# A change to a kernel

A Trainium2 kernel in raw Bass. Each change is traced through the code before it is run; then its result is given, and at the end why.

## The inputs

From the reference program:

~~~python
D_MODEL = 1024
BATCH = 1
SEQ = 256
DEPTH = 1
CHUNK = 64
Q_BLOCK = 128
MEM_LEN = 256
EPS = 1e-6
MLA_HEADS = 4
MLA_Q_RANK = 256
MLA_KV_RANK = 128
MLA_NOPE = 64
MLA_ROPE = 32
MLA_V = 128
ROPE_THETA = 10000.0
FOX_HEADS = 4
FOX_DIM = 64
CHK_HEADS = 4
CHK_DIM = 64
CHK_LEFT = 8
BAND = (CHK_LEFT + 1) * CHUNK
REL_MAX = 128
REL_SIZE = (CHUNK - 1) + REL_MAX + 1
A_WIDTH = MLA_HEADS * MLA_V
B_WIDTH = FOX_HEADS * FOX_DIM
C_WIDTH = CHK_HEADS * CHK_DIM
MIX_WIDTH = A_WIDTH + B_WIDTH + C_WIDTH
IN_SIZES = (MLA_Q_RANK, MLA_KV_RANK, MLA_ROPE,
            B_WIDTH, B_WIDTH, B_WIDTH, FOX_HEADS,
            C_WIDTH, C_WIDTH, C_WIDTH)
IN_WIDTH = sum(IN_SIZES)
IN_SPLIT_POINTS = tuple(int(v) for v in np.cumsum(IN_SIZES)[:-1])
CROSS_HEADS = 4
CROSS_DIM = 128
CROSS_WIDTH = CROSS_HEADS * CROSS_DIM
FFN_HIDDEN = ((-(-(8 * D_MODEL) // 3) + 255) // 256) * 256
DEPTH_2 = 2
N_EVEN = (DEPTH_2 + 1) // 2
N_ODD = DEPTH_2 // 2
GM_GROUPS = 4
GM_CH = D_MODEL // 8
def setup_inputs(seed=0):
    out = dict(first_inputs(seed))
    for name, value in second_inputs(seed + 1).items():
        if name != "x":
            out[name + "_2"] = value
    return out
def setup_inputs(seed=0):
    import zlib
    import numpy as np
    out = dict(_drawn_inputs(seed))
    spreads = {}
    factors = {'norm_cross': 8.0,
     'norm_mem': 6.01,
     'norm_mix_2': 5.898,
     'norm_ffn_2': 38.6,
     'ev_g_v_2': 41.723,
     'ev_b_s_2': 30.842,
     'ev_pool_scale_2': 22.169,
     'od_lam_q1_2': 64.0,
     'od_lam_k1_2': 64.0,
     'od_lam_q2_2': 131.375,
     'od_lam_k2_2': 7.397,
     'od_g_sub_2': 200.0,
     'final_norm_2': 22.5,
     'norm_ffn': 5.046}
    for name, (base, spread) in spreads.items():
        noise = np.random.default_rng([zlib.crc32(name.encode()), seed]).standard_normal(out[name].shape)
        drawn = base * np.exp(spread * noise) if base else spread * noise
        out[name] = jnp.asarray(drawn.astype(out[name].dtype))
    for name, factor in factors.items():
        out[name] = (out[name] * factor).astype(out[name].dtype)
    return out
~~~

## The kernel

This version passes the check below. Parts that the changes do not touch are left out, as marked.

~~~python
from contextlib import ExitStack
import numpy as np
import concourse.bass as bass
from concourse import mybir
P = 128
D = 1024
KT = D // P
T = 256
NB = T // P
EPS = 1e-6
NEG = -1e30
MLA_H, NOPE, ROPE, MLA_V = 4, 64, 32, 128
# ... lines 13 to 29 left out
AX = mybir.AxisListType.X
# ... lines 31 to 82 left out
def program(nc, d, out):
    ctx = ExitStack()
    with ctx:
# ... lines 86 to 88 left out
        def sem(name):
            if name not in sems:
                sems[name] = ctx.enter_context(nc.semaphore(name))
            return sems[name]
# ... lines 93 to 104 left out
        X = sb("X", NB * D)[:, :].rearrange("p (b n) -> p b n", b=NB)
        cols = sb("cols", NCOLS)
        ident = sb("ident", P)[:, :]
        iota = sb("iota", P)[:, :]
        MOD = sb("MOD", 96)
# ... lines 110 to 114 left out
        ps = ctx.enter_context(nc.psum_tensor("ps", [P, 8, 512], F32))
# ... lines 116 to 126 left out
        def bc(a, n):
            return a.unsqueeze(2).to_broadcast([a.shape[0], a.shape[1], n])
        def r3(a, n):
            return a.rearrange("p (a b) -> p a b", a=n)
# ... lines 131 to 133 left out
        one = Region()
# ... lines 135 to 138 left out
        relb = one.take(2 * 4 * T).rearrange("p (b h k) -> p b h k", b=2, h=4)
# ... lines 140 to 180 left out
        two = Region()
# ... lines 182 to 242 left out
        mx = r3(sb("mx", 16)[:, :], 4)
        sums = r3(sb("sums", 16)[:, :], 4)
# ... lines 245 to 251 left out
        def norm(src, dst, segs, junk=None):
            return dict(src=src, dst=dst, segs=segs, junk=junk or dst)
        whole = [(0, D)]
        NORMS = {
# ... lines 256 to 260 left out
            "cross": norm(lambda b: X[:, b, :], lambda b: HN[:, b, :], whole),
# ... lines 262 to 270 left out
        at = 0
        for k, (name, n) in enumerate(NORMS.items()):
            n["no"], n["col"] = k, at
# ... lines 274 to 284 left out
        PAIRED = (0, 2, 1, 3)
        def unit_of(kind, b, g=0):
            u = dict(kind=kind, b=b)
            if kind == "mla":
                u["qk"] = [[(mq_t[0:QK, h, b * P:(b + 1) * P], mk_t[0:QK, h, :])] for h in range(4)]
                u["v"] = lambda kb, h: mkv[:, kb, h * 192 + 64:(h + 1) * 192]
                u["scale"], u["dv"], u["mask"] = float(QK) ** -0.5, 128, chunked
                u["out"] = ymix[:, b, 0:512]
            elif kind == "fox":
                u["qk"] = []
# ... lines 295 to 301 stand in the diff
                u["v"] = lambda kb, m: pc[:, kb, PAIRED[m] * 64:(PAIRED[m] + 1) * 64]
                u["scale"], u["dv"], u["mask"] = 0.125, 64, causal
                u["out"] = ymix[:, b, 512:768]
            elif kind == "chk":
                u["qk"] = []
                for h in PAIRED:
                    q = slice(64 * (h % 2), 64 * (h % 2) + 64)
                    u["qk"].append([(cqk[q, h // 2, b * P:(b + 1) * P], cqk[q, 2 + h // 2, :])])
                u["v"] = lambda kb, m: pe_[:, kb, PAIRED[m] * 64:(PAIRED[m] + 1) * 64]
                u["scale"], u["dv"], u["mask"] = 0.125, 64, "rel"
                u["out"] = ymix[:, b, 768:1024]
            elif kind == "cross":
                u["qk"] = [[(cross_q[:, h, b * P:(b + 1) * P], cross_k[:, h, :])] for h in range(4)]
                u["v"] = lambda kb, h: cross_v[:, kb, h * P:(h + 1) * P]
                u["scale"], u["dv"], u["mask"] = float(P) ** -0.5, 128, None
                u["out"] = cross_o[:, b, :]
            else:
                u["qk"] = []
                for i in range(4):
                    h, q = 2 * g + i % 2, slice(64 * (i // 2), 64 * (i // 2) + 64)
                    u["qk"].append([(dq_t[q, h, b * P:(b + 1) * P], dk_t[q, h, :])])
                u["v"] = lambda kb, i: proj[:, kb, 2048 + (2 * g + i % 2) * P:2048 + (2 * g + i % 2 + 1) * P]
                u["scale"], u["dv"], u["mask"] = 0.125, 128, causal_3
# ... lines 325 to 330 left out
            if i == 0 and high_0 is None:
                return None
            if i == 0:
                return r3(act_parts_r[:, high_0:high_0 + SLOT], KT), r3(act_parts_r[:, low_0:low_0 + SLOT], KT)
            return r3(parts_r[:, 0:SLOT], KT), r3(weights_low((stage, 1)), KT)
        ATT = {"self": [unit_of(k, b) for k in ("mla", "fox", "chk") for b in range(NB)],
               "cross": [unit_of("cross", b) for b in range(NB)],
               "diff": [unit_of("diff", b, g) for b in range(NB) for g in range(4)]}
        n = 0
# ... lines 340 to 345 stand in the diff
        tile_no = {}
        chunk_no = {name: i for i, name in enumerate(STREAM)}
        released = {}
        HT_PARTS = {"mix": 4, "mem": 8, "ffn": 12, "od": 16}
        def weights(name):
            s = chunk_no[name] % SLOTS
            return ring[:, s * SLOT:s * SLOT + SIZE.get(name, SLOT)]
        def weights_low(name):
            s = chunk_no[name] % SLOTS
# ... lines 355 to 361 left out
        def tile(name):
            return ps[:, tile_no[name] % 8, :]
        def wait_tile(eng, name):
            i = tile_no[name]
            eng.wait_ge(sem(f"filled{i % 8}"), i // 8 + 1)
            return tile(name)
        def drained(ins, name):
            ins.then_inc(sem(f"drained{tile_no[name] % 8}"), 1)
        def wait_drained(eng, name):
            i = tile_no[name]
# ... lines 372 to 397 left out
        def _(pe):
            def claim(name):
                i = len(tile_no)
                tile_no[name] = i
# ... lines 402 to 404 left out
            def publish(ins, name):
                ins.then_inc(sem(f"filled{tile_no[name] % 8}"), 1)
                return sem(f"filled{tile_no[name] % 8}"), tile_no[name] // 8 + 1
# ... lines 408 to 411 left out
            def parts(name, nk=KT):
                pe.wait_ge(sem("weights_low"), split_no[name] + 1)
                return r3(weights_high(name), nk), r3(weights_low(name), nk)
            def turned_in_parts(name, ht_ready=None, x=ht_parts, to=None, tiles=(0, 1)):
                w = parts(name)
                to = name if to is None else to
                for i in tiles:
# ... lines 419 to 421 left out
                    for j in range(2):
                        for k in range(KT):
                            if ht_ready is not None and i == tiles[0] and j == k % 2 == 0:
                                pe.wait_ge(sem("ht_parts"), ht_ready + k // 2 + 1)
                            c = slice(i * 256 + j * P, i * 256 + (j + 1) * P)
# ... lines 427 to 438 left out
            def rows(chunk, name, src, w, n, nk=KT, norm=None, ready=None):
                for b in range(NB):
                    t = claim((name, b))
                    for k in range(nk):
# ... lines 443 to 446 left out
                        mm = pe.matmul(t[:, 0:n], src[:, k, b * P:(b + 1) * P], w[:, k, :],
                                       start=(k == 0), stop=(k == nk - 1))
                    released[chunk] = publish(mm, (name, b))
            def rows_pair(stage, turns):
                norm_ = PAIRS[stage][0]
                at_ = PAIR_NO[stage]
                for i, b in ((0, 0), (1, 0), (0, 1), (1, 1)):
# ... lines 454 to 460 left out
                    c = slice(b * P, (b + 1) * P)
# ... lines 462 to 484 left out
            def fill(t, name):
                for _ in range(FILLERS.get(name, 0)):
                    pe.matmul(t[:, 0:P], ident, iota, start=True, stop=True)
            def turn(norm, nk=KT):
                for b in range(NB):
                    turn_block(norm, b, nk)
            def turn_block(norm, b, nk=KT):
                n = NORMS[norm]
                for i in range(0, nk, 4):
                    t = claim((norm, b, i))
                    if i == 0:
                        fill(t, (norm, b))
                        pe.wait_ge(sem("normed"), NB * n["no"] + b + 1)
                    for k in range(i, min(i + 4, nk)):
                        mm = pe.transpose(t[:, (k - i) * P:(k - i + 1) * P], n["dst"](b)[:, k * P:(k + 1) * P], ident)
                    publish(mm, (norm, b, i))
            def turned_block(tile_, chunk, name, w, b, js=range(2), norm=None):
                c = slice(b * P, (b + 1) * P)
# ... lines 503 to 518 left out
                turned_block(t[0], chunk, (name, 0), parts_of[0], 1, norm=norm)
                turned_block(t[1], chunk, (name, 1), parts_of[1], 1)
            def first_turn(norm):
                return lambda b, k: turn_block(norm, 0) if (b, k) == (1, 6) else None
            def turn_heads(name, src, width, heads):
                for b in range(NB):
                    for i in range(0, heads, 4):
                        t = claim((name, b, i))
                        for h in range(i, i + 4):
                            mm = pe.transpose(t[0:width, (h - i) * P:(h - i + 1) * P],
# ... lines 529 to 560 stand in the diff
                scores(units[1])
                for i, u in enumerate(units):
                    turn_probs(u)
                    if i + 2 < len(units):
                        scores(units[i + 2])
                    if i:
                        values(units[i - 1])
                values(units[-1])
            def spread(name, diag, n=8):
                pe.wait_ge(sem("diag"), SPREADS[name] + 1)
# ... lines 571 to 611 left out
            rows_pair("wo", {(0, 0, 3): ("y", 1), (1, 1, 4): ("cross", 0)})
            wait_weights(pe, ("wcq",))
            turned_by_block("cross", ("wcq",), "wcq")
            pe.wait_ge(sem("stored"), STORED["wcq"])
            attention(ATT["cross"])
# ... lines 617 to 640 left out
            for c in range(6):
# ... lines 642 to 644 left out
                nk = 4 if c < 5 else 2
                w = parts(name, nk)
                pe.wait_ge(sem("act_ready"), (4 * c + nk) // 2)
                order = [(k, b) for k in range(nk) for b in range(NB)] if c < 5 else [(k, b) for b in range(NB) for k in range(nk)]
# ... lines 649 to 658 left out
            def experts(l):
# ... lines 660 to 667 left out
                def queries_in_parts(h):
# ... lines 669 to 672 left out
                    for i in range(2):
                        c = slice(i * P, (i + 1) * P)
# ... lines 675 to 698 left out
                for bank in range(8):
                    pe.wait_ge(sem(f"drained{bank}"), (len(tile_no) - 1 - bank) // 8 + 1)
# ... lines 701 to 714 left out
                for b in range(NB):
                    t = claim((f"slots_{l}", b))
                    for a in range(3):
                        mm = pe.transpose(t[:, a * P:(a + 1) * P], chosen[:, a, b, :], ident)
                    publish(mm, (f"slots_{l}", b))
                for bank in range(8):
                    pe.wait_ge(sem(f"drained{bank}"), (len(tile_no) - 1 - bank) // 8 + 1)
# ... lines 722 to 740 left out
                def expert_scores(j, ready):
                    pe.wait_ge(sem("expert_u"), ready)
                    t = ps[:, 4 + j % 2, :]
                    for k in range(KT):
                        c = slice(k * P, (k + 1) * P)
                        pe.matmul(r3(t, 2), exp_uh[:, j % 2, c], ht_both[:, :, k, :], start=(k == 0), stop=False)
                    for k in range(KT):
                        c = slice(k * P, (k + 1) * P)
                        mm = pe.matmul(t[:, 0:T], exp_ul[:, j % E_SLOTS, c], ht_high[:, k, :], start=False, stop=(k == KT - 1))
                    mm.then_inc(sem("expert_scored"), 1)
                def expert_values(j, ready, first=False, last=False, low=None):
# ... lines 752 to 754 left out
                    for b in range(NB):
                        for half in range(2):
                            t, c = slice(b * P, (b + 1) * P), slice(half * 512, (half + 1) * 512)
# ... lines 758 to 848 left out
        def _(act):
            own = [0]
            def step(ins):
                own[0] += 1
                ins.then_inc(sem("act_steps"), 1)
            def settle():
                act.wait_ge(sem("act_steps"), own[0])
            def root(name, x=None, arrived=None, between=lambda: None):
                n = NORMS[name]
                ns = len(n["segs"])
                for b in range(NB):
# ... lines 860 to 866 left out
                    for i, (lo, hi) in enumerate(n["segs"]):
                        step(act.activation(n["junk"](b)[:, lo:hi], n["src"](b)[:, lo:hi], ACT.Square, accum_out=ss[:, c + i:c + i + 1]))
                    settle()
                    for i, j, width in widths(n["segs"]):
                        ins = act.activation(rms[:, c + i:c + j], ss[:, c + i:c + j], ACT.Sqrt, bias=vec[:, 58:59] if name == "sub" else eps,
                                             scale=1.0 / width)
# ... lines 873 to 879 left out
            def gain_second(name, b, g, shift):
                t = wait_tile(act, (name, b, 4))
                for k in range(4, KT):
                    ins = act.activation(HT[:, k, b * P:(b + 1) * P], t[:, (k - 4) * P:(k - 3) * P], ACT.Identity,
                                         bias=shift[:, k:k + 1], scale=g[:, k:k + 1])
# ... lines 885 to 891 left out
            def stored(name):
                last = name_of_last[0]
                i = tile_no[last]
# ... lines 895 to 897 left out
            def put(dst, name, func=ACT.Copy, src=None):
                store(dst, name, func, src)
                name_of_last[0] = name
# ... lines 901 to 910 left out
            def pair_high(stage, i, half):
                k = slice(4 * half, 4 * half + 4)
                wait_weights(act, (stage, i))
                act.activation(pair_parts(stage, i)[0][:, k], r3(weights((stage, i)), KT)[:, k], ACT.Copy).then_inc(sem(f"pair_high_{i}"), 1)
            def pair_tokens_high(stage, b):
                for i in (0, 4):
                    wait_drained(act, (PAIRS[stage][0], b, i))
                c = slice(b * P, (b + 1) * P)
                act.activation(ht_parts[0][:, :, c], HT[:, :, c], ACT.Copy).then_inc(sem("pair_ht_high"), 1)
# ... lines 920 to 932 stand in the diff
                soft(units[0])
                for i, u in enumerate(units):
                    if i + 1 < len(units):
                        soft(units[i + 1])
                    put_probs(u)
                    behind(i)
            act.wait_ge(sem("made"), 3)
            load_table(ACT.Sqrt)
            root("mix", arrived="x_loaded")
# ... lines 942 to 946 left out
            for b in range(NB):
                put(pa[:, b, :], (("win", 0), b), src=lambda t: t[:, 0:416])
            i = tile_no[(("win", 0), 1)]
            act.wait_ge(sem(f"drained{i % 8}"), i // 8 + 1)
            root("lat")
            for i in range(2):
                put(fqk[:, 2 * i:2 * i + 2].rearrange("p a t -> p (a t)"), (("win", 1), i))
            high_part(("win", 3))
            for b in range(NB):
                put(pc[:, b, :], (("win", 2), b), src=lambda t: t[:, 0:260])
            stored("pc")
            high_part(("win", 4))
            for i in range(2):
                put(cqk[:, 2 * i:2 * i + 2].rearrange("p a t -> p (a t)"), (("win", 3), i))
            high_part(("ck",))
            for b in range(NB):
                put(pe_[:, b, :], (("win", 4), b), src=lambda t: t[:, 0:256])
            stored("win")
            for b in range(NB):
                put(mq[:, b, :], ("mq", b), src=lambda t: t[:, 0:384])
            for half in range(2):
                for b in range(NB):
                    put(mkv[:, b, half * 384:(half + 1) * 384], ("mkv", half, b), src=lambda t: t[:, 0:384])
            stored("mla")
            high_part(("cv",))
            for i in range(2):
                put(cross_k[:, 2 * i:2 * i + 2].rearrange("p a t -> p (a t)"), ("ck", i))
            act.wait_ge(sem("forget_in"), 1)
            step(act.activation(fz[:, 2], fz[:, 1], ACT.Exp))
            settle()
            act.activation(fz[:, 3], fz[:, 2], ACT.Ln, bias=unit).then_inc(sem("forget_ln"), 1)
            load_table(ACT.Exp)
            for name, dst in (("mq_t", mq_t), ("mk_t", mk_t)):
                for b in range(NB):
                    put(dst[0:QK, :, b * P:(b + 1) * P], (name, b, 0), src=lambda t: r3(t[0:QK, :], 4))
                    i = tile_no[(name, b, 0)]
                    act.wait_ge(sem(f"drained{i % 8}"), i // 8 + 1)
                    act.sem_inc(sem("heads_turned"), 1)
            for b in range(NB):
                put(cross_v[:, b, :], ("cv", b))
            stored("cv")
            y = NORMS["y"]
            def y_square(u):
                i, b = u["no"] // NB, u["b"]
                lo, hi = y["segs"][i]
                wait_drained(act, ("o", u["no"]))
                c = y["col"] + 3 * b + i
                step(act.activation(HN[:, b, lo:hi], ymix[:, b, lo:hi], ACT.Square, accum_out=ss[:, c:c + 1]))
            attention(ATT["self"], lambda i: y_square(ATT["self"][i - 2]) if i >= 2 else None)
            load_table(ACT.Sqrt)
            for b in range(NB):
# ... lines 998 to 1000 left out
                step(act.activation(rms[:, c:c + 1], ss[:, c:c + 1], ACT.Sqrt, bias=eps, scale=1.0 / 512))
                act.activation(rms[:, c + 1:c + 3], ss[:, c + 1:c + 3], ACT.Sqrt, bias=eps, scale=1.0 / 256).then_inc(sem("rooted"), 1)
# ... lines 1003 to 1005 left out
            act.wait_ge(sem("normed"), NB * y["no"] + NB)
# ... lines 1007 to 1010 left out
            root("cross", "wo")
# ... lines 1012 to 1014 left out
            load_table(ACT.Exp)
            for i in range(2):
                put(cross_q[:, 2 * i:2 * i + 2].rearrange("p a t -> p (a t)"), ("wcq", i))
            stored("wcq")
            attention(ATT["cross"])
            load_table(ACT.Sqrt)
            for b in range(NB):
                put(cross_t[:, :, b * P:(b + 1) * P], ("cross_t", b, 0), src=lambda t: r3(t, 4))
                i = tile_no[("cross_t", b, 0)]
# ... lines 1024 to 1027 left out
            for i in range(FT // 2):
                if i >= 2:
                    act.wait_ge(sem("act_ready"), i - 1)
                put(silu_g[:, i % 2], (("gu", i), 0), ACT.Silu)
                t = tile_no[(("gu", i), 0)]
# ... lines 1033 to 1039 left out
            for b in range(NB):
# ... lines 1041 to 1044 left out
                step(act.activation(HN[:, b, :], X[:, b, :], ACT.Square, accum_out=ss[:, end + b:end + b + 1]))
# ... lines 1046 to 1049 left out
                act.activation(HN[:, b, :], x_rows[:, b, :], ACT.Square, accum_out=ss[:, mix + b:mix + b + 1]).then_inc(sem("end_squares"), 1)
# ... lines 1051 to 1054 left out
            def sub_squares(b):
                act.wait_ge(sem("y_ready"), 2 + b)
                for i, (lo, hi) in enumerate(sub["segs"]):
                    c = sub["col"] + 8 * b + i
                    step(act.activation(HN[:, b, lo:hi], do[:, b, lo:hi], ACT.Square, accum_out=ss[:, c:c + 1]))
            def sub_root(b):
                c = slice(sub["col"] + 8 * b, sub["col"] + 8 * b + 8)
                settle()
                act.activation(rms[:, c], ss[:, c], ACT.Sqrt, bias=vec[:, 58:59], scale=1.0 / P).then_inc(sem("rooted"), 1)
            def experts(l):
# ... lines 1065 to 1067 left out
                def put_queries(h):
                    put(pq_t[:, 2 * h:2 * h + 2].rearrange("p a t -> p (a t)"), ((("pq", l, h // 2), h % 2), 0))
                    stored(f"pq_{l}_{h}")
                def put_scores(h):
                    put(sc[:, 2 * h:2 * h + 2].rearrange("p s b n -> p (s b n)"), (f"sc_{l}", h))
# ... lines 1073 to 1081 left out
                for q in range(4):
                    k = slice(2 * q, 2 * q + 2)
# ... lines 1084 to 1102 left out
                act.activation(chosen_h[:, 2], fin_v.rearrange("p (h b) k -> p h b k", b=NB), ACT.Exp).then_inc(sem("gate_exp"), 1)
# ... lines 1104 to 1127 left out
                def expert(j, turn=None):
                    def at_(n, each=1):
                        return n if turn is None else turn * (STEP * each) + n
                    def arrived(kind, n):
                        count = 16 * (l * len(range(n % E_SLOTS, TILES, E_SLOTS)) + n // E_SLOTS + 1) if kind == "v" else \
                            16 * (l * LATE // E_SLOTS + (n - EARLY) // E_SLOTS + 1)
                        act.wait_ge(sem(f"expert_{kind}{n % E_SLOTS}_arrived"), count if turn is None else turn * (16 * STEP // E_SLOTS) + count)
# ... lines 1135 to 1153 left out
            for i in range(2):
                put(ug_t[:, 2 * i:2 * i + 2].rearrange("p a t -> p (a t)"), (("ev", 0), i), ACT.Gelu)
            for b in range(NB):
                put(vg[:, b, :], (("ev", 1), b), ACT.Gelu)
# ... lines 1158 to 1160 left out
            act.activation(bn.rearrange("p (b n) -> p b n", b=2)[:, :, 2:3], bn.rearrange("p (b n) -> p b n", b=2)[:, :, 1:2],
                           ACT.Sqrt, bias=eps).then_inc(sem("v_root"), 1)
            for b in range(NB):
                put(pl[:, b, :], (("ev", 2), b))
            put(bs_row.rearrange("p a b -> p (a b)"), ("spread", "b_s", 0))
            stored("ev")
            for i in range(0, 8, 4):
                put(diag_2[:, i * P:(i + 4) * P], ("spread", "g1_0", i))
            stored("g1_0")
            for g in range(0, 4, 2):
                put(pl_t[:, g:g + 2].rearrange("p a t -> p (a t)"), ("pool", g))
                i = tile_no[("pool", g)]
# ... lines 1173 to 1179 left out
            for i in range(6):
                for b in range(NB):
                    put(proj[:, b, i * 512:(i + 1) * 512], (("od", i), b))
# ... lines 1183 to 1186 left out
                if i == 0:
# ... lines 1188 to 1191 left out
                    act.activation(lam2, lam2, ACT.Exp).then_inc(sem("lam_exp"), 1)
            stored("od")
            for a, (name, dst) in enumerate((("dq_t", dq_t), ("dk_t", dk_t))):
                for b in range(NB):
                    for h in (0, 4):
                        put(dst[:, h:h + 4, b * P:(b + 1) * P], (name, b, h), src=lambda t: r3(t, 4))
                        i = tile_no[(name, b, h)]
                        act.wait_ge(sem(f"drained{i % 8}"), i // 8 + 1)
                        act.sem_inc(sem("heads_turned"), 1)
            for i in range(0, 8, 4):
                put(rt3.rearrange("p a n -> p (a n)")[:, i * P:(i + 4) * P], ("spread", "g1_1", i))
# ... lines 1203 to 1206 left out
            wait_tile(act, ("s", ATT["diff"][-1]["no"], 1))
# ... lines 1208 to 1216 left out
        def _(dve):
            own = [0]
            def step(ins):
                own[0] += 1
                ins.then_inc(sem("dve_steps"), 1)
# ... lines 1222 to 1224 left out
            def minus_two_over_rms(name, b):
                n = NORMS[name]
                ns = len(n["segs"])
                dve.wait_ge(sem("rooted"), NB * n["no"] + b + 1)
                c = slice(n["col"] + b * ns, n["col"] + (b + 1) * ns)
# ... lines 1230 to 1232 left out
                for i, j, width in widths(n["segs"]):
                    step(dve.tensor_scalar(mean[:, i:j], ss[:, c][:, i:j], 1.0 / width, e, ALU.mult, ALU.add))
# ... lines 1235 to 1243 left out
                step(dve.scalar_tensor_tensor(out=r, in0=sq, scalar=-3.0, in1=r, op0=ALU.add, op1=ALU.mult))
# ... lines 1245 to 1252 left out
                    ins = dve.tensor_scalar(n["dst"](b)[:, lo:hi], n["src"](b)[:, lo:hi], r[:, i:i + 1], -0.5, ALU.mult, ALU.mult)
# ... lines 1254 to 1257 left out
            def scale(name, blocks=range(NB)):
                for b in blocks:
                    scale_block(name, b)
            def gain(name, dst, g, shift=None, nk=KT):
                for b in range(NB):
                    gain_block(name, b, dst, g, shift, nk)
                gained(name, shift, nk)
            def gain_block(name, b, dst, g, shift=None, nk=KT):
                for i in range(0, nk if shift is None else 4, 4):
                    j = min(i + 4, nk)
# ... lines 1268 to 1271 left out
                    else:
                        for k in range(i, j):
                            ins = dve.tensor_scalar(dst[:, k, b * P:(b + 1) * P], t[:, (k - i) * P:(k - i + 1) * P], g[:, k:k + 1],
                                                    shift[:, k:k + 1], ALU.mult, ALU.add)
# ... lines 1276 to 1278 left out
            def gained(name, shift=None, nk=KT):
                last = 4 * ((nk - 1) // 4) if shift is None else 0
# ... lines 1281 to 1285 left out
            def split_ht(src=HT, dst=ht_parts):
                quarter = [slice(2 * q, 2 * q + 2) for q in range(4)]
# ... lines 1288 to 1302 left out
            def wait_own_tile(name):
                i = tile_no[name]
                dve.wait_ge(sem(f"drained{i % 8}"), i // 8 + 1)
            def pair_low(stage, i, half):
                k = slice(4 * half, 4 * half + 4)
# ... lines 1308 to 1310 left out
            def pair_tokens_low(stage, b):
                c = slice(b * P, (b + 1) * P)
                dve.wait_ge(sem("pair_ht_high"), NB * PAIR_NO[stage] + b + 1)
                dve.tensor_tensor(ht_parts[1][:, :, c], HT[:, :, c], ht_parts[0][:, :, c].bitcast(F32), ALU.subtract).then_inc(sem("pair_ht"), 1)
            def add_to_x(tiles, row=None, norm=None, first=lambda: None, before_last=lambda: None):
                for n, ((b, half), name) in enumerate(tiles):
# ... lines 1317 to 1320 left out
                    if row is None:
                        drained(dve.tensor_tensor(part, part, t, ALU.add), name)
                    else:
                        tmp = hn_flat[:, (2 * b + half) * 512:(2 * b + half + 1) * 512]
                        drained(dve.tensor_tensor(tmp, t, row[:, half * 512:(half + 1) * 512], ALU.mult), name)
                        wait_own_tile(name)
                        step(dve.tensor_tensor(part, part, tmp, ALU.add))
                    if half == 1:
                        for tile_ in range(n + 1):
                            wait_own_tile(tiles[tile_][1])
                        settle()
                        dve.sem_inc(sem("x_ready"), 1)
                        if b == 0 and norm is not None:
                            scale_block(norm, 0)
# ... lines 1335 to 1354 stand in the diff
                step(dve.reciprocal(rinv[:, k, :], sums[:, u["no"] % 4, :]))
                settle()
                w = rinv[:, k, :]
                if u["kind"] == "diff":
                    step(dve.tensor_tensor(wcoef[:, k, :], w, coef, ALU.mult))
                    settle()
                    w = wcoef[:, k, :]
                t = wait_tile(dve, ("o", u["no"]))
                n = 4 * u["dv"]
                if u["kind"] in ("fox", "chk"):
                    dst = u["out"].rearrange("p (a b n) -> p b a n", a=2, b=2)
                    src = t[:, 0:n].rearrange("p (b a n) -> p b a n", a=2, b=2)
                    w = w.rearrange("p (b a) -> p b a", b=2).unsqueeze(3).to_broadcast([P, 2, 2, u["dv"]])
                else:
                    dst = r3(u["out"] if u["kind"] != "diff" else dtmp[:, k, :], 4)
                    src, w = r3(t[:, 0:n], 4), bc(w, u["dv"])
                drained(dve.tensor_tensor(dst, src, w, ALU.mult), ("o", u["no"]))
                if u["kind"] == "diff":
                    wait_own_tile(("o", u["no"]))
                    pair = dtmp[:, k, :].rearrange("p (m h n) -> p h m n", h=2, m=2)
                    step(dve.tensor_tensor(r3(u["out"], 2), pair[:, :, 0, :], pair[:, :, 1, :], ALU.add))
            def attention(units, behind=lambda i: None):
                soft(units[0])
                soft(units[1])
                for i, u in enumerate(units):
                    if i + 2 < len(units):
                        dve.wait_ge(sem("probs"), u["no"] + 1)
# ... lines 1382 to 1387 left out
                wait_own_tile(("o", units[-1]["no"]))
                settle()
            ada_done = [0]
            def modulation(n):
                for b in range(ada_done[0], ada_done[0] + n):
# ... lines 1393 to 1396 left out
                    dve.tensor_tensor_reduce(out=x, in0=x, in1=c_row, scale=1.0, scalar=0.0, op0=ALU.mult, op1=ALU.add,
                                             accum_out=MOD[:, b:b + 1]).then_inc(sem("ada_block_read"), 1)
                ada_done[0] += n
            def add_ada_bias(l):
                dve.wait_ge(sem("ada_block_read"), (48, ADA_BLOCKS)[l])
                part = MOD[:, 48 * l:48 * l + 48]
                step(dve.tensor_tensor(part, part, col("ada_b", 48 * l, 48), ALU.add))
                settle()
            def mod_gain(g, l, i):
                step(dve.scalar_tensor_tensor(out=gain_of(l, i), in0=mod(l, i), scalar=1.0, in1=g, op0=ALU.add, op1=ALU.mult))
                settle()
                return gain_of(l, i)
            def diagonal(name, dst, v, n=8, factor=1.0):
                settle()
                dve.scalar_tensor_tensor(out=r3(dst[:, 0:n * P], n), in0=ident.unsqueeze(1).to_broadcast([P, n, P]), scalar=factor,
                                         in1=bc(v, P), op0=ALU.mult, op1=ALU.mult).then_inc(sem("diag"), 1)
            def rotate(dst1, dst2, x1, x2, c, s, tmp):
# ... lines 1414 to 1418 left out
                step(dve.tensor_tensor(dst2, tmp[2], tmp[3], ALU.add))
# ... lines 1420 to 1423 left out
            scale("mix")
# ... lines 1425 to 1427 left out
            scale("mem")
            low_part(("win", 2))
            scale("lat")
            lat_g = cols[:, COLS["q_norm"][0]:COLS["q_norm"][0] + 3]
            gain("lat", lat_t, lat_g, nk=3)
# ... lines 1433 to 1438 left out
            for h in range(4):
                step(dve.tensor_tensor(relb[:, :, h, :], relb[:, :, h, :], chunked, ALU.add))
            dve.wait_ge(sem("stored"), STORED["pc"])
            step(dve.tensor_tensor(fz[:, 0], pc[:, :, 256:260], col("f_bias").unsqueeze(1).to_broadcast([P, NB, 4]), ALU.add))
# ... lines 1443 to 1448 left out
            dve.wait_ge(sem("stored"), STORED["mla"])
            for b in range(NB):
                q = mq[:, b, :].rearrange("p (h n) -> p h n", h=4)
                c = rot[:, b, 0:16].unsqueeze(1).to_broadcast([P, 4, 16])
                s = rot[:, b, 16:32].unsqueeze(1).to_broadcast([P, 4, 16])
# ... lines 1454 to 1487 left out
            add_to_x([((b, i), (("wo", i), b)) for b in range(NB) for i in range(2)], norm="cross",
                     first=lambda: gain_block("cross", 0, HT, col("norm_cross")))
            scale("cross", [1])
            gain_block("cross", 1, HT, col("norm_cross"))
            gained("cross")
# ... lines 1493 to 1495 left out
            attention(ATT["cross"])
# ... lines 1497 to 1500 left out
            scale("ffn", [1])
# ... lines 1502 to 1505 left out
            for i in range(FT // 2):
# ... lines 1507 to 1510 left out
                pair = slice(2 * i, 2 * i + 2)
# ... lines 1512 to 1525 left out
            def end_add(b):
                for half in range(2):
                    t = wait_tile(dve, ("down", b, half))
                    part = X[:, b, half * 512:(half + 1) * 512]
                    drained(dve.tensor_tensor(part, part, t, ALU.add), ("down", b, half))
# ... lines 1531 to 1533 left out
            def end_times_row(b):
                for half in range(2):
                    c = slice(half * 512, (half + 1) * 512)
# ... lines 1537 to 1545 left out
            def end_means(b):
                m = newton[:, 16 * b:16 * b + 8]
                dve.wait_ge(sem("end_squares"), b + 1)
                step(dve.tensor_scalar(m[:, 0:1], ss[:, end + b:end + b + 1], 1.0 / D, EPS, ALU.mult, ALU.add))
# ... lines 1550 to 1552 left out
                step(dve.scalar_tensor_tensor(out=m[:, 1:2], in0=ss[:, mix + b:mix + b + 1], scalar=1.0 / D, in1=m[:, 2:3], op0=ALU.mult, op1=ALU.add))
                settle()
                dve.sem_inc(sem("end_means"), 1)
            def end_scale(b):
# ... lines 1557 to 1564 left out
                step(dve.scalar_tensor_tensor(out=r, in0=sq, scalar=-3.0, in1=r, op0=ALU.add, op1=ALU.mult))
# ... lines 1566 to 1578 left out
            def end_rows(name, dst):
                for b in range(NB):
                    r = minus_two_over_rms(name, b)[2]
                    for half in range(2):
                        c = slice(half * 512, (half + 1) * 512)
# ... lines 1584 to 1586 left out
            def experts(l):
                scale(f"peer_{l}", [1])
                gain_block(f"peer_{l}", 1, HT, gain_of(l, 4), mod(l, 3))
                gained(f"peer_{l}", mod(l, 3))
                for q in range(4):
                    k = slice(2 * q, 2 * q + 2)
                    dve.wait_ge(sem("choice_high"), 4 * l + q + 1)
                    dve.tensor_tensor(ht_c[1][:, k], HT[:, k], ht_c[0][:, k].bitcast(F32), ALU.subtract).then_inc(sem("choice_ht"), 1)
                lo, hi = slice(0, 8), slice(8, 16)
# ... lines 1596 to 1612 left out
                for i in range(4):
                    m = slice(4 * i, 4 * i + 4)
# ... lines 1615 to 1619 left out
                    step(dve.tensor_tensor(cand[:, m, 0:16], v0[:, :, 0:1].to_broadcast([P, 4, TOPK]), v1, ALU.add))
                    step(dve.tensor_tensor(cand[:, m, 16:72].rearrange("p m (i j) -> p m i j", j=8),
                                           v0[:, :, 1:8].unsqueeze(3).to_broadcast([P, 4, 7, 8]),
                                           v1[:, :, 0:8].unsqueeze(2).to_broadcast([P, 4, 7, 8]), ALU.add))
                    step(dve.tensor_tensor(cand[:, m, 72:80], v0[:, :, 8:16], v1[:, :, 0:1].to_broadcast([P, 4, 8]), ALU.add))
# ... lines 1625 to 1628 left out
                    q = slice(64 * i, 64 * i + 64)
# ... lines 1630 to 1641 left out
                    step(dve.tensor_scalar(row, row, -1.0, 0.0, ALU.add, ALU.max))
                    step(dve.scalar_tensor_tensor(out=column, in0=whole_p, scalar=72.0, in1=column, op0=ALU.is_lt, op1=ALU.mult))
                    settle(1)
                    step(dve.scalar_tensor_tensor(out=row, in0=whole_p, scalar=-64.0, in1=row, op0=ALU.add, op1=ALU.max))
# ... lines 1646 to 1652 left out
                    for a in range(2):
                        step(dve.tensor_tensor(r3(eq[:, i % 2, a], 64), iota[:, 0:TOPK].unsqueeze(1).to_broadcast([P, 64, TOPK]),
# ... lines 1655 to 1659 left out
                    for a in range(2):
                        e = eq[:, i % 2, a].rearrange("p (m k n) -> p m k n", m=4, k=TOPK)
                        settle(1)
                        step(dve.tensor_tensor(e, e, top_f[:, a, m].unsqueeze(2).to_broadcast([P, 4, TOPK, TOPK]), ALU.mult))
                    for a in range(2):
                        settle(1 + a)
                        picked = eq[:, i % 2, a].rearrange("p (h b k n) -> p h b k n", h=2, b=NB, n=TOPK)
                        for b in range(NB):
                            step(dve.tensor_reduce(chosen_h[:, a, 2 * i:2 * i + 2, b], picked[:, :, b], AX, ALU.add))
                dve.wait_ge(sem("gate_exp"), l + 1)
                gate = chosen_h[:, 2]
                step(dve.tensor_reduce(gsum[:, 1].rearrange("p (h b) -> p h b", b=NB), gate, AX, ALU.add))
# ... lines 1672 to 1767 left out
                def expert(j, turn=None):
# ... lines 1769 to 1777 left out
                    dve.tensor_tensor(e, ps[:, 4 + j % 2, 0:T], half_s[:, j % 2], ALU.add).then_inc(sem("expert_summed"), 1)
# ... lines 1779 to 1844 left out
            for b in range(NB):
# ... lines 1846 to 1851 left out
                dve.tensor_tensor(part, part, ug_t[:, :, c], ALU.add).then_inc(sem("even_spatial"), 1)
# ... lines 1853 to 1963 left out
            def step(ins):
                own[0] += 1
                ins.then_inc(sem("pool_steps"), 1)
# ... lines 1967 to 2007 left out
        def _(sp):
# ... lines 2009 to 2011 left out
            sp.dma_start(ident, d["perm"][:, 0:P]).then_inc(sem("consts"), 16)
# ... lines 2013 to 2088 left out
            sp.dma_start(relb.rearrange("p b h k -> p (b h k)"), d["rel"]).then_inc(sem("masks"), 16)
# ... lines 2090 to 2138 left out
def _layout(a):
# ... lines 2140 to 2144 left out
    for i, name in enumerate(STREAM):
        kind, j = name[0], name[1] if len(name) > 1 else 0
# ... lines 2147 to 2232 left out
~~~

## The check

Each version is built for the chip and then run in the instruction-level simulator with its race detector on. The run must end, and the outputs must be finite and agree with the reference within bounds. A version can fail by a data race, a semaphore race, a deadlock, NaN or inf, wrong values, a read of memory that it has not written, or a refusal by the build. The simulator fills memory that was never written with NaN and refuses most reads of bytes that still belong to an earlier tile.

## Change 1, to the kernel above

~~~diff
--- before.py
+++ after.py
@@ -295,7 +295,7 @@
                 for h in PAIRED:
                     q = slice(64 * (h % 2), 64 * (h % 2) + 64)
                     pairs = [(fqk[q, h // 2, b * P:(b + 1) * P], fqk[q, 2 + h // 2, :])]
-                    for s in range(NB):
+                    for s in range(b + 1):
                         pairs.append((tri[:, s, b * P:(b + 1) * P], flb[:, s, h, :]))
                         pairs.append((nfl[:, s, h, :], tri[:, s, :]))
                     u["qk"].append(pairs)
@@ -340,6 +340,8 @@
         for units in ATT.values():
             for u in units:
                 u["no"] = n
+                u["kb"] = NB if u["kind"] == "cross" else u["b"] + 1
+                u["hp"] = 4 // u["kb"]
                 sbuf, pbuf, ptbuf = (s_buf3, p_buf3, pt_buf3) if u["kind"] == "diff" else (s_buf, p_buf, pt_buf)
                 u["s"], u["p"], u["pt"] = sbuf[:, n % 2], pbuf[:, n % 2], ptbuf[:, n % 2]
                 n += 1
@@ -529,32 +531,34 @@
                                               src[:, b, h * width:(h + 1) * width], ident)
                         publish(mm, (name, b, i))
             def scores(u):
-                for half in range(2):
+                n, hp = u["kb"] * P, u["hp"]
+                for half in range(u["kb"]):
                     t = claim(("s", u["no"], half))
-                    for m in range(2):
-                        pairs = u["qk"][2 * half + m]
+                    for m in range(hp):
+                        pairs = u["qk"][hp * half + m]
                         for i, (q, k) in enumerate(pairs):
-                            mm = pe.matmul(t[:, m * T:(m + 1) * T], q, k, start=(i == 0), stop=(i == len(pairs) - 1))
+                            mm = pe.matmul(t[:, m * n:(m + 1) * n], q, k[:, 0:n], start=(i == 0), stop=(i == len(pairs) - 1))
                     publish(mm, ("s", u["no"], half))
             def turn_probs(u):
-                for half in range(2):
+                nk, hp = u["kb"], u["hp"]
+                for half in range(nk):
                     t = claim(("pt", u["no"], half))
                     if half == 0:
                         fill(t, ("probs", u["no"]))
                         pe.wait_ge(sem("probs"), u["no"] + 1)
-                    for m in range(2):
-                        for kb in range(NB):
-                            mm = pe.transpose(t[:, (2 * m + kb) * P:(2 * m + kb + 1) * P],
-                                              u["p"][:, 2 * half + m, kb * P:(kb + 1) * P], ident)
+                    for m in range(hp):
+                        for kb in range(nk):
+                            mm = pe.transpose(t[:, (nk * m + kb) * P:(nk * m + kb + 1) * P],
+                                              u["p"][:, hp * half + m, kb * P:(kb + 1) * P], ident)
                     publish(mm, ("pt", u["no"], half))
             def values(u):
                 t = claim(("o", u["no"]))
                 fill(t, ("values", u["no"]))
                 pe.wait_ge(sem("probs_turned"), u["no"] + 1)
                 for m in range(4):
-                    for kb in range(NB):
+                    for kb in range(u["kb"]):
                         mm = pe.matmul(t[:, m * u["dv"]:(m + 1) * u["dv"]], u["pt"][:, m, kb, :], u["v"](kb, m),
-                                       start=(kb == 0), stop=(kb == NB - 1))
+                                       start=(kb == 0), stop=(kb == u["kb"] - 1))
                 publish(mm, ("o", u["no"]))
             def attention(units):
                 scores(units[0])
@@ -920,13 +924,17 @@
             def soft(u):
                 k = u["no"] % 4
                 act.wait_ge(sem("maxima"), u["no"] + 1)
+                n = u["kb"] * P
                 for m in range(4):
-                    ins = act.activation(u["p"][:, m, :], u["s"][:, m, :], ACT.Exp, bias=mx[:, k, m:m + 1], accum_out=sums[:, k, m:m + 1])
+                    ins = act.activation(u["p"][:, m, 0:n], u["s"][:, m, 0:n], ACT.Exp, bias=mx[:, k, m:m + 1], accum_out=sums[:, k, m:m + 1])
                 ins.then_inc(sem("probs"), 1)
             def put_probs(u):
-                for half in range(2):
-                    put(u["pt"][:, 2 * half:2 * half + 2].rearrange("p m a q -> p (m a q)"), ("pt", u["no"], half))
-                i = tile_no[("pt", u["no"], 1)]
+                if u["kb"] == 1:
+                    put(u["pt"][:, :, 0, :], ("pt", u["no"], 0), src=lambda t: r3(t, 4))
+                else:
+                    for half in range(2):
+                        put(u["pt"][:, 2 * half:2 * half + 2].rearrange("p m a q -> p (m a q)"), ("pt", u["no"], half))
+                i = tile_no[("pt", u["no"], u["kb"] - 1)]
                 act.wait_ge(sem(f"drained{i % 8}"), i // 8 + 1)
                 act.sem_inc(sem("probs_turned"), 1)
             def attention(units, behind=lambda i: None):
@@ -1335,20 +1343,24 @@
                             first()
             def soft(u):
                 k = u["no"] % 4
-                for half in range(2):
+                n, hp = u["kb"] * P, u["hp"]
+                for half in range(u["kb"]):
                     t = wait_tile(dve, ("s", u["no"], half))
-                    dst = u["s"][:, 2 * half:2 * half + 2, :]
+                    dst, src = u["s"][:, hp * half:hp * (half + 1), 0:n], r3(t, hp)
                     if u["mask"] is None:
-                        ins = dve.tensor_scalar(dst, r3(t, 2), u["scale"], None, ALU.mult)
+                        ins = dve.tensor_scalar(dst, src, u["scale"], None, ALU.mult)
                     else:
-                        if isinstance(u["mask"], str):
-                            mask = relb[:, u["b"], half::2, :]
-                        else:
-                            mask = u["mask"][:, u["b"], :].unsqueeze(1).to_broadcast([P, 2, T])
-                        ins = dve.scalar_tensor_tensor(out=dst, in0=r3(t, 2), scalar=u["scale"], in1=mask, op0=ALU.mult, op1=ALU.add)
+                        for m in range(0, hp, 2 if isinstance(u["mask"], str) else hp):
+                            if isinstance(u["mask"], str):
+                                mask, mm = relb[:, u["b"], half + m // 2::2, 0:n], slice(m, m + 2)
+                            else:
+                                mask, mm = u["mask"][:, u["b"], 0:n].unsqueeze(1).to_broadcast([P, hp, n]), slice(0, hp)
+                            ins = dve.scalar_tensor_tensor(out=dst[:, mm], in0=src[:, mm], scalar=u["scale"], in1=mask, op0=ALU.mult, op1=ALU.add)
+                            if mm.stop < hp:
+                                step(ins)
                     drained(ins, ("s", u["no"], half))
-                wait_own_tile(("s", u["no"], 1))
-                dve.tensor_reduce(mx[:, k, :], u["s"], AX, ALU.max, negate=True).then_inc(sem("maxima"), 1)
+                wait_own_tile(("s", u["no"], u["kb"] - 1))
+                dve.tensor_reduce(mx[:, k, :], u["s"][:, :, 0:n], AX, ALU.max, negate=True).then_inc(sem("maxima"), 1)
             def weigh(u):
                 k = u["no"] % 2
                 dve.wait_ge(sem("probs"), u["no"] + 1)
~~~

### Trace

1. The diff, hunk by hunk.
- Hunk 1: the fox bias pairs run over `s in range(b + 1)`; touches `tri`, `flb`, `nfl`.
- Hunk 2: new `u["kb"]` (1 for block 0 of non-cross units, else 2) and `u["hp"]` (4 or 2).
- Hunk 3 (PE): `scores` and `turn_probs` claim `kb` tiles; `k[:, 0:n]`; `values` sums over `kb` key blocks. Touches tile numbering, banks, `filled*`, `drained*`.
- Hunk 4 (ACT): `soft` cut to `0:n`; `put_probs` has one put for `kb == 1`; `probs_turned` follows the last tile.
- Hunk 5 (DVE): `soft` cut to `0:n`, `relb` mask in two instructions, one new `step`; max over `0:n`.

2. Numbers. Units 0 to 5 are mla, fox, chk with b = 0, 1; cross is 6, 7; diff is 8 to 11 (b = 0) and 12 to 15 (b = 1). For kb = 1: n = 128, hp = 4, 4 × 128 = 512 columns, one bank. For kb = 2: n = 256, hp = 2, the old layout, and every changed index reduces to the old one.

3. Is dropping keys 128 to 255 right for block 0? Queries 0 to 127 under a causal mask never see them. With CHUNK = 64 those queries lie in chunks 0 and 1 and those keys in chunks 2 and 3. `relb` has `chunked` added at `relb[:, :, h, :]`. The mask contents are left out; the names `chunked`, `causal`, `causal_3` point to no later keys. Cross keeps kb = NB.

4. Fox pairs, b = 0. The dropped pairs are s = 1: `tri[:, 1, 0:P]` with `flb`, and `nfl[:, 1, h, :]` with `tri[:, 1, :]`. These form cumulative sums; tokens 128 to 255 add nothing to a sum that ends at a query or key below 128. `tri[:, 0, :][:, 0:128]` and `flb[:, 0, h, :][:, 0:128]` are slices of 256-wide operands. For b = 1, `range(2)` is unchanged. The values hold.

5. Accumulation in one bank. Four groups now share a tile, each opening with `start=(i == 0)`. The Trainium skill, "PSUM — Partial Sum Buffer", states that such a start clears the written-bits of the whole bank but not the data, and warns about groups open together. Here group m runs all its pairs before group m + 1 starts, and finished columns are never added to again. In `values` with kb = 1 each matmul has start and stop both true. No partial sum is lost.

6. Row tiles in one bank. The same page states that two TensorE writes from different row tiles of one tiling mode may not hit one bank and quadrant together, and that software must order them. The question: which heads now share a tile?
- `PAIRED = (0, 2, 1, 3)` and `q = slice(64 * (h % 2), 64 * (h % 2) + 64)`. So `qk[0]`, `qk[1]` (heads 0, 2) read partitions 0 to 63, and `qk[2]`, `qk[3]` (heads 1, 3) read partitions 64 to 127.
- Before: half 0 took `qk[0:2]`, half 1 took `qk[2:4]`, each with its own `claim`. Each row tile had its own bank; that is what the ordering by `PAIRED` produces.
- After, chk unit 4 (b = 0): `range(u["kb"])` is one trip, one claim, m = 0 to 3.
 m = 0: `cqk[0:64]`, columns 0:128. m = 1: `cqk[0:64]`, 128:256. m = 2: `cqk[64:128]`, 256:384. m = 3: `cqk[64:128]`, 384:512.
- All four outputs span 128 partitions of one bank. Between m = 1 and m = 2 the loop holds no wait; the only increment is `publish(mm, ...)` after m = 3.
- The Trainium skill, "TensorE: Matmul & The Clock Gate", says matmuls start and end in program order, yet those on distinct row groups run concurrently, a few nanoseconds apart. Order of ending does not keep the two writes apart.
The m = 1 and m = 2 matmuls, K = 64 at rows 0 and 64, write one bank with nothing between them: a bank conflict.

7. Other units, same test.
- mla unit 0: all four heads read `mq_t[0:QK]`, starting at row 0, so a single row position.
- fox unit 2: heads 0, 2 at rows 0 to 63, heads 1, 3 at rows 64 to 127, in one bank. Two full 128-row matmuls (`tri`/`flb`, `nfl`/`tri`) stand between the m = 1 and m = 2 query matmuls. They occupy every row group, but no semaphore is present, so the conflict is possible here, and earlier than unit 4.
- diff units 8 to 11: `q = slice(64 * (i // 2), ...)` gives rows 0, 0, 64, 64 with one pair each: the pattern of unit 4, four more times.

8. Tile counts. `claim` numbers tiles by `len(tile_no)`, and the `filled*` and `drained*` waits derive from `tile_no`. For unit 0: ("s",0,0) is published once and drained once by DVE. In the rel case with hp = 4, m = 0 gives `step(ins)` (stop 2 < 4), and m = 2 gives `drained(ins, ...)`; each instruction has one increment. With a broadcast mask the loop is `range(0, 4, 4)`, one trip, no step. ("pt",0,0) is put once. `maxima`, `probs` and `probs_turned` still rise once a unit. `("s", ATT["diff"][-1]["no"], 1)` is unit 15, kb = 2, and exists. The body of `claim` and any fixed tile numbers are left out. No deadlock shows.

9. The rel mask. kb = 1: m = 0 takes `relb[:, 0, 0::2]`, heads 0, 2; m = 2 takes `1::2`, heads 1, 3, matching `PAIRED`. kb = 2: m = 0 only, `half::2`. The reduce waits on `wait_own_tile`, which follows the second instruction; the first writes `dst[:, 0:2]` and signals only `dve_steps`. DVE's queue is strict FIFO, and the second instruction intervenes before the reduce. The reduce has no direct wait on the first write, a weaker suspicion of the same class. `own[0]` counts the extra step, so `settle` stays exact.

10. Unwritten bytes. For kb = 1, `s` and `p` are written and read at `0:128` only. The transposes fill columns `(1*m + 0)*P`, 0 to 512, all read by `r3(t, 4)`. `pt[:, :, 0, :]` is written and `values` reads kb = 0 only. The destination is a 3-D SBUF pattern, legal for ScalarE; the body of `store` is left out. No space is added.

11. Weighing. Values, counts and written ranges hold. The fault is step 6: row tiles 0 and 64 written into one bank without order, certain by construction at chk unit 4 and diff units 8 to 11, possible at fox unit 2. Raw Bass leaves such ordering to the kernel. Whether the builder refuses it is not shown by the printed lines. The forecast is a PSUM bank conflict in `scores`.

Verdict before the run: it fails with a data race (chance of passing: 22 in 100).

### Result

The version failed with a data race.

~~~text
PsumBankConflict: PSUM bank conflict (core 0): PE WRITE(ps) and the earlier PE WRITE(ps) both use PSUM bank 6, partitions 0-31, and nothing orders them: the earlier instruction is PE instruction #532 and engine PE is only synchronized with PE instructions through #514. PSUM collision: two Tensor Engine matmuls from different row tiles (stationary operands at SBUF partitions 0 and 64, tiling mode 64x128) write the same PSUM bank quadrant (partitions 0-127 and 0-127) without ordering. The PE array runs different row tiles of one tiling mode concurrently; on trn2 this is NRT error 1004 (PSUM_COLLISION) at 4 or more fp32 columns per matmul and silently wrong sums at 1-2 columns.
Prior Instruction I-649 :  PE Matmult out=[dt.float32@ps_set+3200:[[4096, 128], [1, 128]]] in=[dt.float32@arena_set+5248:[[32768, 64], [1, 128]], dt.float32@arena_set+4736:[[32768, 64], [1, 128]]] start_tensor_calc=True stop_tensor_calc=False tile_size=(64, 128) tile_position=(0, 0) 
Current Instruction I-652 :  PE Matmult out=[dt.float32@ps_set+3328:[[4096, 128], [1, 128]]] in=[dt.float32@arena_set+2102144:[[32768, 64], [1, 128]], dt.float32@arena_set+2101632:[[32768, 64], [1, 128]]] start_tensor_calc=True stop_tensor_calc=False tile_size=(64, 128) tile_position=(64, 0) 
~~~

## Trying a fix

Steps 6 and 7 found it. Bank 6, `ps_set+3200` then `+3328`, stationary partitions 0 then 64, `stop_tensor_calc=False`: fox unit 2, m = 1 then m = 2, I-649 and I-652. Separate score tiles also cover chk 4 and diff 8 to 11, without stalling PE; mla keeps one.

~~~diff
--- before.py
+++ after.py
@@ -343,4 +343,5 @@
                 u["kb"] = NB if u["kind"] == "cross" else u["b"] + 1
                 u["hp"] = 4 // u["kb"]
+                u["sh"] = 1 if u["kb"] == 1 and u["kind"] == "mla" else 2
                 sbuf, pbuf, ptbuf = (s_buf3, p_buf3, pt_buf3) if u["kind"] == "diff" else (s_buf, p_buf, pt_buf)
                 u["s"], u["p"], u["pt"] = sbuf[:, n % 2], pbuf[:, n % 2], ptbuf[:, n % 2]
@@ -532,6 +533,6 @@
                         publish(mm, (name, b, i))
             def scores(u):
-                n, hp = u["kb"] * P, u["hp"]
-                for half in range(u["kb"]):
+                n, hp = u["kb"] * P, 4 // u["sh"]
+                for half in range(u["sh"]):
                     t = claim(("s", u["no"], half))
                     for m in range(hp):
@@ -1344,21 +1345,18 @@
             def soft(u):
                 k = u["no"] % 4
-                n, hp = u["kb"] * P, u["hp"]
-                for half in range(u["kb"]):
+                n, hp = u["kb"] * P, 4 // u["sh"]
+                for half in range(u["sh"]):
                     t = wait_tile(dve, ("s", u["no"], half))
-                    dst, src = u["s"][:, hp * half:hp * (half + 1), 0:n], r3(t, hp)
+                    dst, src = u["s"][:, hp * half:hp * (half + 1), 0:n], r3(t[:, 0:hp * n], hp)
                     if u["mask"] is None:
                         ins = dve.tensor_scalar(dst, src, u["scale"], None, ALU.mult)
                     else:
-                        for m in range(0, hp, 2 if isinstance(u["mask"], str) else hp):
-                            if isinstance(u["mask"], str):
-                                mask, mm = relb[:, u["b"], half + m // 2::2, 0:n], slice(m, m + 2)
-                            else:
-                                mask, mm = u["mask"][:, u["b"], 0:n].unsqueeze(1).to_broadcast([P, hp, n]), slice(0, hp)
-                            ins = dve.scalar_tensor_tensor(out=dst[:, mm], in0=src[:, mm], scalar=u["scale"], in1=mask, op0=ALU.mult, op1=ALU.add)
-                            if mm.stop < hp:
-                                step(ins)
+                        if isinstance(u["mask"], str):
+                            mask = relb[:, u["b"], half::2, 0:n]
+                        else:
+                            mask = u["mask"][:, u["b"], 0:n].unsqueeze(1).to_broadcast([P, hp, n])
+                        ins = dve.scalar_tensor_tensor(out=dst, in0=src, scalar=u["scale"], in1=mask, op0=ALU.mult, op1=ALU.add)
                     drained(ins, ("s", u["no"], half))
-                wait_own_tile(("s", u["no"], u["kb"] - 1))
+                wait_own_tile(("s", u["no"], u["sh"] - 1))
                 dve.tensor_reduce(mx[:, k, :], u["s"][:, :, 0:n], AX, ALU.max, negate=True).then_inc(sem("maxima"), 1)
             def weigh(u):
~~~

Each score tile now holds heads of one row position, and bank reuse still passes through the drained waits. Claims, drains and waits all follow `sh`; the probability tiles keep `kb`. The relative mask needs one instruction per tile again, so the extra write disappears. The risks are the shifted tile numbers in lines left out and a fault the first one hid, such as a wait that the shorter tile sequence no longer supplies. Chance of passing: 77 in 100.

The patched version passed the check.

The run confirms that one row position per score tile clears the check; no chip was used. The patch cures the fault. It gives up the single score tile for fox, chk and diff at block 0, and keeps the shorter key range and the single probability tile. The run does not show that this is "without stalling PE": the patch adds no wait between the matmuls of a tile, but each further claimed tile reuses a bank that must first be drained. The mask hunk was not tested alone.

## Why change 1 failed

The Trainium skill, "PSUM — Partial Sum Buffer", gives the rule that decides the case: two TensorE writes from different row tiles of one tiling mode into one bank and quadrant need ordering by software. Before the change, each half had its own `claim`, and `PAIRED` (for diff, `i // 2`) put heads of one row position in each half, so each row tile wrote its own bank. At block 0 the change makes one `claim` for all four heads, so the matmuls at rows 0 and 64 write one bank with no wait between them.

On a chip (not run) the back-to-back chk and diff pairs would likely raise error 1004; whether the two intervening matmuls shield the fox pair was not tried.

The trace in hindsight. Step 6 found the rule and the lines; step 7 named fox unit 2 as the earlier site. The result settles step 7's "possible": the checker does not count the two intervening matmuls as ordering. It settles step 11's doubt too: the build accepted the kernel. The run stopped before chk unit 4 and diff units 8 to 11, so their conflicts were not shown. Step 9's weaker suspicion was not run, since the patched version has one `relb` instruction per tile. The first kernel and the patched version both pass, though, and where a unit has two score tiles their reduce also waits only for the later of two DVE writes. Steps 3, 4, 8 and 10 rested on left-out lines (masks, `tri`, `claim`, `store`), and step 7 assumed 128 rows for the bias operands; the patched version's pass shows no fault in what it keeps of them.

To carry over. When a change puts more matmuls into one PSUM bank, list the start partition and row count of each one's operands. Matmuls from different row tiles of one tiling mode, such as rows 0 to 63 and rows 64 to 127, need separate banks, outputs in different quadrants, or a semaphore wait or an explicit drain between them. Other matmuls standing between them did not satisfy the checker.
